# A change to a kernel

A Trainium2 kernel in Tile. Each change is traced through the code before it is run; then its result is given, and at the end why.

## The inputs

From the reference program:

~~~python
D_MODEL = 1024
BATCH = 1
SEQ = 1024
DEPTH = 1
N_RET_HEADS = 4
RET_QK_DIM = 128
RET_V_DIM = 2 * RET_QK_DIM
RET_QK_W = N_RET_HEADS * RET_QK_DIM
RET_V_W = N_RET_HEADS * RET_V_DIM
CHUNK = 128
ROPE_BASE = 10000.0
POOL_WINDOWS = (2, 4, 8, 16)
POOL_GROUPS = len(POOL_WINDOWS)
POOL_GROUP_DIM = 128
POOL_W = POOL_GROUPS * POOL_GROUP_DIM
D_FF = 4 * D_MODEL
IN_COLS = 2 * RET_QK_W + 2 * RET_V_W + POOL_W + 2 * D_MODEL
EPS = 1e-6
kernel_name = "hybrid_retention_pool_gated_block"
_drawn_inputs = setup_inputs
def setup_inputs(seed: int = 0) -> dict:
    key = jax.random.key(seed)
    ks = jax.random.split(key, 16)
    L = DEPTH
    f32 = jnp.float32
    def nrm(k, shape, fan_in):
        return jax.random.normal(k, shape, f32) * (fan_in ** -0.5)
    def gain(k, shape):
        return 1.0 + 0.02 * jax.random.normal(k, shape, f32)
    return {
        "x": jax.random.normal(ks[0], (BATCH, SEQ, D_MODEL), f32),
        "ln_mix": gain(ks[1], (L, D_MODEL)),
        "w_in": nrm(ks[2], (L, D_MODEL, IN_COLS), D_MODEL),
        "b_gate": 0.02 * jax.random.normal(ks[3], (L, 2 * D_MODEL), f32),
        "gn_gain": gain(ks[4], (L, RET_V_W)),
        "w_ret_up": nrm(ks[5], (L, RET_V_W, D_MODEL), RET_V_W),
        "pool_w": nrm(ks[6], (L, POOL_GROUPS, POOL_GROUP_DIM, POOL_GROUP_DIM), POOL_GROUP_DIM),
        "pool_scale": gain(ks[7], (L, POOL_W)),
        "w_pool_up": nrm(ks[8], (L, POOL_W, D_MODEL), POOL_W),
        "w_o": nrm(ks[9], (L, D_MODEL, D_MODEL), D_MODEL),
        "ln_mlp": gain(ks[10], (L, D_MODEL)),
        "w_up": nrm(ks[11], (L, D_MODEL, D_FF), D_MODEL),
        "w_down": nrm(ks[12], (L, D_FF, D_MODEL), D_FF),
        "ln_final": gain(ks[13], (D_MODEL,)),
    }
def setup_inputs(seed=0):
    import zlib
    import numpy as np
    out = dict(_drawn_inputs(seed))
    spreads = {}
    factors = {'ln_mix': 3.295,
     'b_gate': 8.0,
     'gn_gain': 30.74,
     'pool_scale': 23.947,
     'ln_mlp': 12.996,
     'ln_final': 7.477}
    for name, (base, spread) in spreads.items():
        noise = np.random.default_rng([zlib.crc32(name.encode()), seed]).standard_normal(out[name].shape)
        drawn = base * np.exp(spread * noise) if base else spread * noise
        out[name] = __import__('jax').numpy.asarray(drawn.astype(out[name].dtype))
    for name, factor in factors.items():
        out[name] = (out[name] * factor).astype(out[name].dtype)
    return out
~~~

## The kernel

This version passes the check below.

~~~python
from contextlib import ExitStack
import numpy as np
import concourse.bass as bass
import concourse.tile as tile
from concourse import mybir
from concourse._compat import with_exitstack
from concourse.masks import make_identity
F32 = mybir.dt.float32
F32R = mybir.dt.float32r
AF = mybir.ActivationFunctionType
ALU = mybir.AluOpType
PSUM = bass.MemoryType.PSUM
P = 128
D = 1024
S = 1024
KT = D // P
TT = S // P
HALF = 512
NH = 4
DK = 128
DV = 256
CH = 128
WINDOWS = (2, 4, 8, 16)
DFF = 4096
NF = DFF // P
NJ = NF // 2
NLAST = 4
BUILD = ((0,), (1,), (2, 3), ())
BESIDE = {
    1: ("pool", 0), 3: ("pool", 1), 4: ("ret", 0), 5: ("pool", 2),
    6: ("ret", 1), 7: ("pool", 3), 8: ("ret", 2), 9: ("ret", 3),
}
EPS = 1e-6
GAMMA = [1.0 - 2.0 ** (-5.0 - h) for h in range(NH)]
V_LNM, V_GNG, V_BG, V_PSC, V_LNL, V_LNF, V_N = 0, 8, 16, 32, 36, 44, 52
@with_exitstack
def block_kernel(ctx: ExitStack, tc: tile.TileContext, a: dict, out: bass.AP):
    nc = tc.nc
    ctx.enter_context(nc.allow_low_precision("float32 operands are carried as exact pairs"))
    consts = ctx.enter_context(tc.tile_pool(name="consts", bufs=1))
    apool = ctx.enter_context(tc.tile_pool(name="apool", bufs=1))
    wpool = ctx.enter_context(tc.tile_pool(name="wpool", bufs=4))
    rpool = ctx.enter_context(tc.tile_pool(name="rpool", bufs=2))
    stat = ctx.enter_context(tc.tile_pool(name="stat", bufs=2))
    pmm = ctx.enter_context(tc.tile_pool(name="pmm", bufs=5, space=PSUM))
    paux = ctx.enter_context(tc.tile_pool(name="paux", bufs=3, space=PSUM))
    nc.scalar.preload_act_table_set("sigmoid_and_others")
    idle = apool.tile([P, HALF], mybir.dt.bfloat16, tag="a", name="idle", bufs=5)
    nc.vector.memset(idle, 0.0)
    awake = pmm.tile([P, HALF], F32, tag="mm", name="awake")
    for i in range(12):
        nc.tensor.matmul(awake, idle[:, :P], idle, start=True, stop=True)
    ident = consts.tile([P, P], F32, name="ident")
    make_identity(nc, ident)
    ones = consts.tile([P, 2], F32, name="ones")
    nc.gpsimd.memset(ones, 1.0)
    nhalf = consts.tile([P, 4], F32, name="nhalf")
    nc.gpsimd.memset(nhalf, -0.5)
    vec = consts.tile([P, V_N], F32, name="vec")
    decays = consts.tile([P, 3, NH], F32, name="decays")
    mask = consts.tile([P, NH, CH], F32, tag="mask", name="mask")
    corr = consts.tile([P, 4, 16], F32, name="corr")
    BUFS = {"h": 16, "r": 16, "a": 5, "e": 4}
    def a_tile(tag, name, dtype=F32, shape=(P, S)):
        return apool.tile(list(shape), dtype, tag=tag, name=name, bufs=BUFS[tag])
    def pair_tile(tag, name):
        return a_tile(tag, name, F32R, (P, 2, HALF))
    def mm_bank(name):
        return pmm.tile([P, HALF], F32, tag="mm", name=name)
    def aux_bank(name):
        return paux.tile([P, HALF], F32, tag="aux", name=name)
    def w_tile(name, dtype=F32R):
        return wpool.tile([P, 2 * S], dtype, tag="w", name=name)
    def load_raw(src, name):
        raw = rpool.tile([P, S], F32, tag="raw", name=f"raw_{name}")
        nc.sync.dma_start(raw, src)
        return raw
    def split_weights(raw, hi, lo, on_vector=False):
        if on_vector:
            nc.vector.tensor_copy(hi, raw)
        else:
            nc.scalar.activation(hi, raw, AF.Copy)
        nc.vector.tensor_tensor(lo, raw, hi.bitcast(F32), ALU.subtract)
    def load_split(src, hi, lo, name):
        split_weights(load_raw(src, name), hi, lo)
    def load_piece(src, name, cols=P, raw=None, on_vector=False):
        w = w_tile(name)
        raw = raw if raw is not None else load_raw(src, name)
        split_weights(raw, w[:, :S], w[:, S:], on_vector)
        return w.rearrange("p (s k j) -> p s k j", s=2, j=cols)
    def load_wide(src, name, raws=None):
        whi, wlo = w_tile(name + "_hi"), w_tile(name + "_lo")
        for i in range(2):
            sl = slice(i * S, (i + 1) * S)
            raw = raws[i] if raws else load_raw(src[i], f"{name}_{i}")
            split_weights(raw, whi[:, sl], wlo[:, sl])
        return [w.rearrange("p (k j) -> p k j", j=256) for w in (whi, wlo)]
    PASSES = ((0, 0), (0, 1), (1, 0))
    def product(ps, nk, stationary, moving):
        n = nk * len(PASSES)
        i = 0
        for k in range(nk):
            for sa, sb in PASSES:
                nc.tensor.matmul(
                    ps, stationary(k, sa), moving(k, sb), start=i == 0, stop=i == n - 1
                )
                i += 1
    def feature_major(ps, w, x, half, nk=KT, j0=0):
        product(
            ps, nk,
            lambda k, s: w[:, s, k, j0 : j0 + P],
            lambda k, s: x[k][half][:, s, :],
        )
    def split_pair(dst, src):
        nc.scalar.activation(dst[:, 0, :], src, AF.Copy)
        nc.vector.tensor_tensor(dst[:, 1, :], src, dst[:, 0, :].bitcast(F32), ALU.subtract)
    def split_scaled(dst, ps, scale):
        nc.scalar.activation(dst[:, 0, :], ps, AF.Copy, scale=scale)
        nc.vector.scalar_tensor_tensor(
            dst[:, 1, :], ps, scale, dst[:, 0, :].bitcast(F32), ALU.mult, ALU.subtract
        )
    def rstd_of(ssq, name, n):
        tag = f"rstd_{name}" if name[0] == "a" else "rstd"
        rstd = stat.tile([P, n], F32, tag=tag, name=f"rstd_{name}")
        if name[0] == "z":
            nc.scalar.activation(rstd, ssq, AF.Copy, scale=1.0 / D, bias=EPS)
        else:
            nc.vector.tensor_scalar(rstd, ssq, 1.0 / D, EPS, ALU.mult, ALU.add)
        nc.gpsimd.tensor_tensor(rstd, rstd, nhalf[:, :n], ALU.pow)
        return rstd
    def spread(rstd, n, name):
        ps = aux_bank(f"spread_{name}")
        for t in range(n):
            nc.tensor.transpose(
                ps[:, t * P : (t + 1) * P], rstd[:, t : t + 1].to_broadcast([P, P]), ident
            )
        return ps[:, : n * P]
    def token_rstd(sums, name):
        n = sums[0].shape[1] // P
        ps = aux_bank(f"sums_{name}")
        for t in range(n):
            for i, part in enumerate(sums):
                nc.tensor.matmul(
                    ps[:, t : t + 1], part[:, t * P : (t + 1) * P], ones[:, :1],
                    start=i == 0, stop=i == len(sums) - 1,
                )
        return spread(rstd_of(ps[:, :n], name, n), n, name)
    dram = ctx.enter_context(tc.tile_pool(name="dram", bufs=1, space=bass.MemoryType.DRAM))
    def dram_tile(name, shape):
        return dram.tile(list(shape), F32, name=name)
    def pair_dram(name, n):
        return dram_tile(name, (n, P, 2, HALF))
    def store_pair(dst, t):
        nc.gpsimd.dma_start(dst, t.bitcast(F32))
    def load_pair(t, src):
        nc.sync.dma_start(t.bitcast(F32), src)
    B11, B21, B22, T1, T2, T3, T4 = range(7)
    def seven(name, src, moving, done, late=False, after=None, tags="a"):
        raw = w_tile(f"raw_{name}", F32)
        nc.sync.dma_start(raw, src)
        raw = raw.rearrange("p (b j) -> p b j", b=4)
        a11, a12, a22, a21 = (raw[:, i, :] for i in range(4))
        tmp = w_tile(f"tmp_{name}", F32).rearrange("p (b j) -> p b j", b=4)
        p1, u2, u4, s3 = (tmp[:, i, :] for i in range(4))
        s1, s2, s4 = a21, a11, a12
        ws = {}
        def stationary(x, src, *adds):
            for dst, u, v in adds:
                nc.vector.tensor_tensor(dst, u, v, ALU.add)
            ws[x] = pair_tile(tags[len(ws) % len(tags)], f"w{x}_{name}")
            split_pair(ws[x], src)
        def mult(ps, x, ks=range(4), start=True):
            for k in ks:
                for n, (sa, sb) in enumerate(PASSES):
                    nc.tensor.matmul(
                        ps, ws[x][:, sa, k * P : (k + 1) * P], moving[x][k][:, sb, :],
                        start=start and k == 0 and n == 0, stop=k == 3 and n == 2,
                        skip_group_check=not start,
                    )
        X, Y = mm_bank(f"ps_X{name}"), aux_bank(f"ps_Y{name}")
        Z, V = mm_bank(f"ps_Z{name}"), mm_bank(f"ps_V{name}")
        groups = {
            B11: (X, (a11,)),
            T2: (Y, (s2, (s3, a11, a21), (s1, a21, a22), (s2, s1, a11))),
            T1: (Z, (s1,)),
            T3: (V, (s3,)),
        }
        rest = range(4)
        if late:
            rest = (3,)
            for x, (ps, made) in groups.items():
                stationary(x, *made)
                mult(ps, x, range(3))
        def opening(x):
            ps, made = groups[x]
            if not late:
                stationary(x, *made)
            mult(ps, x, rest)
        def closing(ps, x, *made):
            stationary(x, *made)
            mult(ps, x, start=False)
        opening(B11)
        nc.scalar.activation(p1, X, AF.Copy)
        opening(T2)
        nc.vector.tensor_tensor(u2, p1, Y, ALU.subtract)
        closing(X, B21, a12)
        done(0, 0, X)
        if after:
            after()
        opening(T1)
        nc.vector.tensor_tensor(u4, u2, Z, ALU.add)
        opening(T3)
        done(1, 1, V, u4)
        closing(Z, B22, s4, (s4, a12, s2))
        done(0, 1, Z, u2)
        closing(V, T4, a22)
        done(1, 0, V, u2)
    def moving_blocks(lo, hi):
        l0, l1 = lo[:, :HALF], lo[:, HALF:]
        h0, h1 = hi[:, :HALF], hi[:, HALF:]
        yield B11, l0
        nc.vector.tensor_tensor(l0, l0, l1, ALU.subtract)
        yield T1, l0
        nc.vector.tensor_tensor(l1, h1, l1, ALU.subtract)
        yield T3, l1
        yield B22, h1
        nc.vector.tensor_tensor(h1, h1, l0, ALU.add)
        yield T2, h1
        yield B21, h0
        nc.vector.tensor_tensor(h0, h1, h0, ALU.subtract)
        yield T4, h0
    xT = a["xT"].rearrange("(k p) t -> p k t", p=P)
    hT = [[None, None] for _ in range(KT)]
    nc.scalar.dma_start(vec, a["vec"])
    raw_q = rpool.tile([P, S], F32, tag="raw", name="raw_w_qT0")
    xt = [[None] * (KT // 2) for _ in range(2)]
    def load_xT(half, pairs=range(KT // 2)):
        for kp in pairs:
            xt[half][kp] = a_tile("r", f"xT{half}_{kp}", shape=(P, 2, HALF))
            nc.sync.dma_start(
                xt[half][kp], xT[:, 2 * kp : 2 * kp + 2, half * HALF : (half + 1) * HALF]
            )
    xs = []
    def load_x(half):
        for t in range(4 * half, 4 * half + 4):
            xs.append(a_tile("r", f"x_{t}"))
            nc.sync.dma_start(xs[t], a["x"][t * P : (t + 1) * P, :])
    xt[0][0] = a_tile("r", "xT0_0", shape=(P, 2, HALF))
    nc.sync.dma_start(raw_q[:, :HALF], a["w_fm"][0][:, :HALF])
    nc.scalar.dma_start(xt[0][0][:, 0, :], xT[:, 0, :HALF])
    nc.sync.dma_start(xt[0][0][:, 1, :], xT[:, 1, :HALF])
    load_xT(0, (1,))
    nc.sync.dma_start(raw_q[:, HALF:], a["w_fm"][0][:, HALF:])
    raw_k = load_raw(a["w_fm"][4], "w_kT0")
    load_xT(0, (2, 3))
    load_xT(1)
    R1 = a_tile("a", "R1")
    load_x(0)
    cosT, sinT = a_tile("r", "cosT"), a_tile("r", "sinT")
    nc.sync.dma_start(cosT, a["cosT"])
    nc.sync.dma_start(sinT, a["sinT"])
    raw_q1 = load_raw(a["w_fm"][1], "w_qT1")
    load_x(1)
    raw_v = [load_raw(a["w_v"][0][0], "w_v0_0")]
    raw_v.append(load_raw(a["w_v"][0][1], "w_v0_1"))
    for t, name in ((mask, "mask"), (decays, "decays"), (corr, "corr")):
        nc.sync.dma_start(t, a[name])
    def gained_half(half, ks=range(KT)):
        for k in ks:
            hT[k][half] = pair_tile("h", f"hT{k}_{half}")
            split_scaled(
                hT[k][half], xt[half][k // 2][:, k % 2, :], vec[:, V_LNM + k : V_LNM + k + 1]
            )
    w_q = w_tile("w_qT0").rearrange("p (s n) -> p s n", s=2)
    for sl in (slice(0, HALF), slice(HALF, S)):
        split_weights(raw_q[:, sl], w_q[:, 0, sl], w_q[:, 1, sl], on_vector=True)
        if sl.start == 0:
            gained_half(0, range(4))
    w_first = {"qT0": w_q.rearrange("p s (k j) -> p s k j", j=P)}
    w_first["kT0"] = load_piece(None, "w_kT0", raw=raw_k)
    gained_half(0, range(4, KT))
    gained_half(1)
    w_first["qT1"] = load_piece(None, "w_qT1", raw=raw_q1)
    rstd1 = []
    for half in range(2):
        sl = slice(half * HALF, (half + 1) * HALF)
        ssq = stat.tile([P, 4], F32, tag="ssq", name=f"ssq_a{half}")
        for t in range(4):
            xh = xs[half * 4 + t]
            nc.scalar.activation(xh, xh, AF.Square, accum_out=ssq[:, t : t + 1])
        rstd1.append(rstd_of(ssq, f"a{half}", 4))
        nc.vector.tensor_copy(R1[:, sl], spread(rstd1[half], 4, f"a{half}"))
        nc.vector.tensor_tensor(cosT[:, sl], cosT[:, sl], R1[:, sl], ALU.mult)
        nc.vector.tensor_tensor(sinT[:, sl], sinT[:, sl], R1[:, sl], ALU.mult)
    def rotary(*wanted):
        ws, dsts = {}, {}
        for col, name in wanted:
            w = w_first.pop(name, None)
            ws[name] = w if w is not None else load_piece(a["w_fm"][col], f"w_{name}")
            dsts[name] = a_tile("r", name)
        order = [(name, half) for half in range(2) for _, name in wanted]
        for name, half in order:
            dst = dsts[name]
            sl = slice(half * HALF, (half + 1) * HALF)
            ps = mm_bank(f"ps_{name}_{half}")
            feature_major(ps, ws[name], hT, half)
            tmp = a_tile("r", f"rot_{name}_{half}", shape=(P, HALF))
            nc.vector.tensor_tensor(dst[:, sl], ps, cosT[:, sl], ALU.mult)
            nc.vector.tensor_tensor(tmp[64:, :], ps[:64, :], sinT[:64, sl], ALU.mult)
            nc.vector.tensor_tensor(tmp[:64, :], ps[64:, :], sinT[64:, sl], ALU.mult)
            nc.vector.tensor_tensor(dst[:, sl], dst[:, sl], tmp, ALU.add)
        return [dsts[name] for _, name in wanted]
    def values(h):
        w = load_wide(a["w_v"][h], f"w_v{h}", raw_v if h == 0 else None)
        v = []
        for pr in range(TT // 2):
            vt = a_tile("r", f"v{h}_{pr}", F32R, (P, 2, 2, DV))
            ps = mm_bank(f"ps_v{h}_{pr}")
            half = pr // 2
            for i in range(2):
                c0 = (pr % 2 * 2 + i) * P
                product(
                    ps[:, i * DV : (i + 1) * DV], KT,
                    lambda k, s: hT[k][half][:, s, c0 : c0 + P],
                    lambda k, s: w[s][:, k, :],
                )
            for i in range(2):
                t = pr % 2 * 2 + i
                split_scaled(
                    vt[:, :, i, :], ps[:, i * DV : (i + 1) * DV], rstd1[half][:, t : t + 1]
                )
            v.append(vt)
        return v
    def exact(ps, lhs, rhs, start=True, stop=True):
        for n, (sa, sb) in enumerate(PASSES):
            nc.tensor.matmul(
                ps, lhs(sa), rhs(sb), start=start and n == 0, stop=stop and n == len(PASSES) - 1
            )
    retn_dram = dram_tile("retn_dram", (KT, P, S))
    def retain(h, qT, kT, v):
        kz, scm = [], []
        for half in range(2):
            ps = aux_bank(f"ps_kt{h}_{half}")
            for t in range(4):
                c = half * 4 + t
                nc.tensor.transpose(
                    ps[:, t * CH : (t + 1) * CH], kT[:, c * CH : (c + 1) * CH], ident
                )
            kz.append(pair_tile("r", f"kz{h}_{half}"))
            split_scaled(kz[half], ps, decays[:, 0, h : h + 1])
            ps = aux_bank(f"ps_s{h}_{half}")
            for t in range(4):
                c = half * 4 + t
                sl = slice(c * CH, (c + 1) * CH)
                nc.tensor.matmul(
                    ps[:, t * CH : (t + 1) * CH], kT[:, sl], qT[:, sl], start=True, stop=True
                )
            pc = ps.rearrange("p (c i) -> p c i", i=CH)
            nc.vector.tensor_tensor(
                pc, pc, mask[:, h : h + 1, :].to_broadcast([P, 4, CH]), ALU.mult
            )
            scm.append(pair_tile("r", f"scm{h}_{half}"))
            split_pair(scm[half], ps)
        def chunk(pairs, c):
            return lambda s: pairs[c // 4][:, s, c % 4 * CH : (c % 4 + 1) * CH]
        def v_of(c):
            return lambda s: v[c // 2][:, s, c % 2, :]
        qp = [pair_tile("r", f"qp{h}_{i}") for i in range(2)]
        for i in range(2):
            split_pair(qp[i], qT[:, i * HALF : (i + 1) * HALF])
        st = a_tile("r", f"st{h}", shape=(P, 4, DV))
        sp = []
        decay = float(GAMMA[h] ** CH)
        for pr in range(4):
            ps = aux_bank(f"ps_kv{h}_{pr}")
            sp.append(a_tile("r", f"sp{h}_{pr}", F32R, (P, 2, 2, DV)))
            for c in range(pr * 2, min(pr * 2 + 2, TT - 1)):
                i = c % 2
                pc = ps[:, i * DV : (i + 1) * DV]
                exact(pc, chunk(kz, c), v_of(c))
                new = st[:, c % 4, :]
                if c == 0:
                    nc.vector.tensor_copy(new, pc)
                else:
                    nc.vector.scalar_tensor_tensor(
                        new, st[:, (c - 1) % 4, :], decay, pc, ALU.mult, ALU.add
                    )
                split_pair(sp[pr][:, :, i, :], new)
        def st_of(c):
            return lambda s: sp[(c - 1) // 2][:, s, (c - 1) % 2, :]
        rn = []
        for half in range(2):
            rt = a_tile("a", f"rn{h}_{half}", shape=(P, 4, DV))
            bst = stat.tile([P, 4, 6], F32, tag="bst", name=f"bst{h}_{half}", bufs=2)
            mv = stat.tile([P, 4, 2], F32, tag="mv", name=f"mv{h}_{half}", bufs=2)
            rs = stat.tile([P, 4], F32, tag="rs", name=f"rs{h}_{half}", bufs=2)
            for pr in range(2):
                ps = aux_bank(f"ps_ret{h}_{half}_{pr}")
                for i in range(2):
                    c = half * 4 + pr * 2 + i
                    pc = ps[:, i * DV : (i + 1) * DV]
                    exact(pc, chunk(scm, c), v_of(c), stop=c == 0)
                    if c > 0:
                        exact(pc, chunk(qp, c), st_of(c), start=False)
                nc.scalar.activation(
                    rt[:, 2 * pr : 2 * pr + 2, :].rearrange("p c e -> p (c e)"), ps, AF.Copy
                )
            for t in range(4):
                nc.vector.bn_stats(bst[:, t, :], rt[:, t, :])
                nc.vector.bn_aggr(mv[:, t, :], bst[:, t, :])
            nc.vector.tensor_scalar(
                rs, mv[:, :, 1], decays[:, 2, h : h + 1], EPS, ALU.mult, ALU.add
            )
            nc.gpsimd.tensor_tensor(rs, rs, nhalf, ALU.pow)
            nc.vector.tensor_scalar(rs, rs, decays[:, 1, h : h + 1], None, ALU.mult)
            nb = stat.tile([P, 4], F32, tag="nb", name=f"nb{h}_{half}", bufs=2)
            nc.vector.scalar_tensor_tensor(nb, mv[:, :, 0], -1.0, rs, ALU.mult, ALU.mult)
            for t in range(4):
                nc.scalar.activation(
                    rt[:, t, :], rt[:, t, :], AF.Identity,
                    bias=nb[:, t : t + 1], scale=rs[:, t : t + 1],
                )
            rn.append(rt)
        return rn
    def transposed(h, rn):
        for e in range(2):
            dst = a_tile("a", f"retn{h}_{e}")
            for half in range(2):
                ps = aux_bank(f"ps_rt{h}_{e}_{half}")
                for t in range(4):
                    nc.tensor.transpose(
                        ps[:, t * P : (t + 1) * P], rn[half][:, t, e * P : (e + 1) * P], ident
                    )
                nc.scalar.activation(dst[:, half * HALF : (half + 1) * HALF], ps, AF.Copy)
            nc.gpsimd.dma_start(retn_dram[2 * h + e], dst)
    ORDER = (B11, T2, T1, T3, B21, B22, T4)
    hx_dram = pair_dram("hx_dram", 28)
    def mixed_blocks(k):
        blocks = []
        for f in (k, k + 4):
            xf = a_tile("e", f"xf{f}")
            nc.gpsimd.dma_start(xf, a["xT"][f * P : (f + 1) * P, :])
            nc.vector.scalar_tensor_tensor(
                xf, xf, vec[:, V_LNM + f : V_LNM + f + 1], R1, ALU.mult, ALU.mult
            )
            blocks.append(xf)
        for x, src in moving_blocks(*blocks):
            t = pair_tile("e", f"hs{x}_{k}")
            split_pair(t, src)
            store_pair(hx_dram[4 * ORDER.index(x) + k], t)
    q, k, v = [None] * NH, [None] * NH, [None] * NH
    q[0], k[0] = rotary((0, "qT0"), (NH, "kT0"))
    (q[1],) = rotary((1, "qT1"))
    v[0] = values(0)
    for h in range(NH):
        n = h + 1
        if n < NH:
            if n > 1:
                (q[n],) = rotary((n, f"qT{n}"))
            (k[n],) = rotary((NH + n, f"kT{n}"))
        rn = retain(h, q[h], k[h], v[h])
        if n < NH:
            transposed(h, rn)
        if n < NH:
            v[n] = values(n)
        for i in BUILD[h]:
            mixed_blocks(i)
    yp_dram = pair_dram("yp_dram", 8)
    u_dram = dram_tile("u_dram", (4, P, S))
    def pool_input(g):
        w = load_piece(a["w_fm"][8 + g], f"w_pu{g}")
        u = a_tile("e", f"u{g}")
        for half in range(2):
            sl = slice(half * HALF, (half + 1) * HALF)
            ps = mm_bank(f"ps_pu{g}_{half}")
            feature_major(ps, w, hT, half)
            nc.vector.tensor_tensor(u[:, sl], ps, R1[:, sl], ALU.mult)
        nc.gpsimd.dma_start(u_dram[g], u)
    def pool(g):
        win = WINDOWS[g]
        cur = u = load_raw(u_dram[g], f"u{g}")
        two = [a_tile("e", f"win{g}_{i}") for i in range(min(2, win // 2))]
        step = 1
        while step < win:
            nx = two[(step.bit_length() - 1) % 2]
            nc.vector.tensor_copy(nx[:, :step], cur[:, :step])
            nc.vector.tensor_tensor(nx[:, step:], cur[:, step:], cur[:, : S - step], ALU.add)
            cur = nx
            step *= 2
        nc.vector.tensor_tensor(cur[:, :16], cur[:, :16], corr[:, g, :], ALU.mult)
        nc.vector.scalar_tensor_tensor(cur, cur, 1.0 / win, u, ALU.mult, ALU.subtract)
        pw = consts.tile([P, 2, P], F32R, tag="mask", name=f"pw{g}")
        pw_raw = rpool.tile([P, P], F32, tag="raw", name=f"pw_raw{g}")
        nc.sync.dma_start(pw_raw, a["pool_w"][:, g * P : (g + 1) * P])
        split_pair(pw, pw_raw)
        for half in range(2):
            pooled = pair_tile("e", f"pooled{g}_{half}")
            split_pair(pooled, cur[:, half * HALF : (half + 1) * HALF])
            ps = aux_bank(f"ps_pw{g}_{half}")
            exact(ps, lambda s: pw[:, s, :], lambda s: pooled[:, s, :])
            dst = pair_tile("e", f"yps{g}_{half}")
            split_scaled(dst, ps, vec[:, V_PSC + g : V_PSC + g + 1])
            store_pair(yp_dram[2 * g + half], dst)
    hx = [[None] * 4 for _ in range(7)]
    for g in range(4):
        pool_input(g)
    for i, x in enumerate(ORDER):
        for k in range(4):
            hx[x][k] = pair_tile("h" if x in (B11, B21, B22) else "r", f"hx{x}_{k}")
            load_pair(hx[x][k], hx_dram[4 * i + k])
    transposed(NH - 1, rn)
    ret_dram = dram_tile("ret_dram", (KT, P, S))
    sg_dram = dram_tile("sg_dram", (2 * KT, P, S))
    gng = stat.tile([P, 2, KT], F32, tag="gng", name="gng", bufs=1)
    for m in range(2):
        nc.vector.tensor_scalar(
            gng[:, m, :], vec[:, V_GNG : V_GNG + KT], -1.0 if m else 1.0, None, ALU.mult
        )
    def mixer_unit(i, late=False, after=None):
        swish = i < 4
        f0 = i if swish else (i - 4) // 4 * KT + i % 4
        tiles = (f0, f0 + 4)
        o = [a_tile("h", f"mx{i}_{f}") for f in tiles]
        if swish:
            for m, f in enumerate(tiles):
                nc.gpsimd.dma_start(o[m], retn_dram[f])
        left = [2, 2]
        def done(m, half, ps, add=None):
            sl = slice(half * HALF, (half + 1) * HALF)
            dst, f = o[m][:, sl], tiles[m]
            sign = -1.0 if m else 1.0
            y = ps
            if swish:
                t = rpool.tile([P, 2, HALF], F32, tag="raw", name=f"sw{f}_{half}")
                z, sig = t[:, 0, :], t[:, 1, :]
            else:
                z = dst
            if add is not None:
                nc.vector.tensor_tensor(z, add, ps, ALU.add)
                y = z
            if swish:
                nc.scalar.activation(sig, y, AF.Sigmoid, scale=sign)
                nc.vector.scalar_tensor_tensor(
                    dst, dst, gng[:, m, f : f + 1], sig, ALU.mult, ALU.mult
                )
                nc.vector.tensor_tensor(dst, dst, y, ALU.mult)
            else:
                nc.scalar.activation(
                    dst, y, AF.Sigmoid, scale=sign, bias=vec[:, V_BG + f : V_BG + f + 1]
                )
            left[m] -= 1
            if not left[m]:
                nc.gpsimd.dma_start(ret_dram[f] if swish else sg_dram[f], o[m])
        seven(f"mx{i}", a["w_mix"][i], hx, done, late=late, after=after)
    rx_dram = pair_dram("rx_dram", 28)
    rx = [[None] * 4 for _ in range(7)]
    def ret_blocks(k):
        blocks = []
        for f in (k, k + 4):
            r = rpool.tile([P, S], F32, tag="raw", name=f"r{f}")
            nc.sync.dma_start(r, ret_dram[f])
            blocks.append(r)
        for x, src in moving_blocks(*blocks):
            t = pair_tile("e", f"rs{x}_{k}")
            split_pair(t, src)
            store_pair(rx_dram[4 * ORDER.index(x) + k], t)
    def load_rx():
        for i, x in enumerate(ORDER):
            for k in range(4):
                rx[x][k] = pair_tile("h" if x in (B11, T1, B22) else "r", f"rx{x}_{k}")
                load_pair(rx[x][k], rx_dram[4 * i + k])
    for i in range(12):
        mixer_unit(i, late=i == 0, after=load_rx if i == 11 else None)
        if i in BESIDE:
            step, n = BESIDE[i]
            (pool if step == "pool" else ret_blocks)(n)
    m_dram = dram_tile("m_dram", (KT, P, S))
    def ret_unit(i, after=None):
        tiles = (i, i + 4)
        o = [a_tile("h", f"m{f}") for f in tiles]
        for m, f in enumerate(tiles):
            nc.gpsimd.dma_start(o[m], sg_dram[f])
        left = [2, 2]
        def done(m, half, ps, add=None):
            dst, y = o[m][:, half * HALF : (half + 1) * HALF], ps
            if add is not None:
                y = rpool.tile([P, HALF], F32, tag="raw", name=f"yr{tiles[m]}_{half}")
                nc.vector.tensor_tensor(y, add, ps, ALU.add)
            nc.vector.scalar_tensor_tensor(
                dst, y, -1.0 if m else 1.0, dst, ALU.mult, ALU.mult
            )
            left[m] -= 1
            if not left[m]:
                nc.gpsimd.dma_start(m_dram[tiles[m]], o[m])
        seven(f"ret{i}", a["w_ret"][i], rx, done, late=i == 0, after=after)
    ypT = []
    def load_pooled():
        for i in range(8):
            y = pair_tile("r", f"ypT{i}")
            load_pair(y, yp_dram[i])
            ypT.append(y)
    for i in range(4):
        ret_unit(i, after=load_pooled if i == 3 else None)
    ypT = [ypT[i : i + 2] for i in range(0, 8, 2)]
    mixT = []
    for f in range(KT):
        if f % 2 == 0:
            w = load_piece(a["w_pool"][f // 2], f"w_po{f}", cols=256)
        sm = w_tile(f"sm{f}", F32).rearrange("p (i t) -> p i t", i=2)
        nc.sync.dma_start(sm[:, 0, :], sg_dram[KT + f])
        nc.sync.dma_start(sm[:, 1, :], m_dram[f])
        pairs = []
        for half in range(2):
            y, m = (sm[:, i, half * HALF : (half + 1) * HALF] for i in range(2))
            ps = mm_bank(f"ps_yp{f}_{half}")
            feature_major(ps, w, ypT, half, nk=4, j0=(f % 2) * P)
            nc.vector.tensor_tensor(y, y, ps, ALU.mult)
            nc.vector.tensor_tensor(m, m, y, ALU.add)
            dst = pair_tile("h", f"mixT{f}_{half}")
            split_pair(dst, m)
            pairs.append(dst)
        mixT.append(pairs)
    x1_dram = dram_tile("x1_dram", (KT, P, S))
    act_dram = [dram_tile(f"act_dram{i}", (NJ, P, 2, HALF)) for i in range(3)]
    act_dram.append(dram_tile("act_dram3", (NJ, P, HALF)))
    sums2 = a_tile("a", "sums2", shape=(P, 2, HALF))
    def add_squares(sums, src, first, name, spare=None):
        if first:
            nc.scalar.activation(sums, src, AF.Square)
        else:
            sq = (spare or mm_bank)(f"sq_{name}")[:, : src.shape[1]]
            nc.scalar.activation(sq, src, AF.Square)
            nc.vector.tensor_tensor(sums, sums, sq, ALU.add)
    h2 = [[None] * 4 for _ in range(7)]
    for k in range(4):
        x1, gained = {}, {}
        order = [(f, half) for f in (k, k + 4) for half in range(2)]
        if k == 3:
            order = [(f, half) for half in range(2) for f in (k, k + 4)]
        ws = {}
        for f, half in order:
            if f not in ws:
                x1[f] = a_tile("a", f"x1_{f}")
                nc.gpsimd.dma_start(x1[f], a["xT"][f * P : (f + 1) * P, :])
                ws[f] = load_piece(a["w_o"][f], f"w_o{f}")
                gained[f] = a_tile("r", f"gained{f}")
            sl = slice(half * HALF, (half + 1) * HALF)
            ps = mm_bank(f"ps_o{f}_{half}")
            feature_major(ps, ws[f], mixT, half)
            nc.vector.tensor_tensor(x1[f][:, sl], x1[f][:, sl], ps, ALU.add)
            add_squares(sums2[:, half, :], x1[f][:, sl], f == 0, f"{f}_{half}")
            nc.scalar.activation(
                gained[f][:, sl], x1[f][:, sl], AF.Copy,
                scale=vec[:, V_LNL + f : V_LNL + f + 1],
            )
        for f in (k, k + 4):
            nc.gpsimd.dma_start(x1_dram[f], x1[f])
        for x, src in moving_blocks(gained[k], gained[k + 4]):
            h2[x][k] = pair_tile("r" if k < 2 else "h", f"mv{x}_{k}")
            split_pair(h2[x][k], src)
    R2 = a_tile("a", "R2")
    for half in range(2):
        sl = slice(half * HALF, (half + 1) * HALF)
        nc.vector.tensor_copy(R2[:, sl], token_rstd([sums2[:, half, :]], f"b{half}"))
    def up(j):
        o = [a_tile(t, f"act{i}_{j}", shape=(P, 2, HALF)) for i, t in enumerate("rrhh")]
        b11, t2, b21, t1, t3, b22, t4 = (o[i // 2][:, i % 2, :] for i in range(7))
        R = [R2[:, :HALF], R2[:, HALF:]]
        def squared_relu(dst, src, half, op):
            nc.vector.scalar_tensor_tensor(dst, src, 0.0, R[half], op, ALU.mult)
            nc.scalar.activation(dst, dst, AF.Square)
        def done(m, half, ps, add=None):
            dst = ((b11, t3), (b21, b22))[m][half]
            if add is not None:
                nc.vector.tensor_tensor(dst, add, ps, ALU.add)
            squared_relu(dst, ps if add is None else dst, half, ALU.min if m else ALU.max)
            if (m, half) == (0, 1):
                nc.vector.tensor_tensor(t1, b11, t3, ALU.subtract)
                nc.vector.tensor_tensor(t3, b22, t3, ALU.subtract)
                nc.vector.tensor_tensor(t2, b22, t1, ALU.add)
                nc.gpsimd.dma_start(act_dram[0][j], o[0])
                nc.gpsimd.dma_start(act_dram[2][j], o[2])
            if (m, half) == (1, 0):
                nc.vector.tensor_tensor(t4, t2, b21, ALU.subtract)
                nc.gpsimd.dma_start(act_dram[1][j], o[1])
                nc.gpsimd.dma_start(act_dram[3][j], t4)
        seven(
            f"up{j}", a["w_up"][j], h2, done, late=j == 0,
            after=begin_down if j == NJ - 1 else None, tags="ae",
        )
    outT = out.rearrange("(f p) t -> f p t", p=P)
    UNITS = range(4)
    T0, TH = slice(0, HALF), slice(HALF, S)
    x1 = [None] * KT
    def load_x1(i):
        t = w_tile(f"x1b_{i}", F32).rearrange("p (h t) -> p h t", h=2)
        nc.vector.tensor_copy(t[:, :, :1], pu[i][:, 1:, :1].to_broadcast([P, 2, 1]))
        for h in range(2):
            x1[i + 4 * h] = t[:, h, :]
            nc.sync.dma_start(t[:, h, :], x1_dram[i + 4 * h])
    def load_row(j, name):
        t = a_tile("r", name)
        nc.sync.dma_start(t, a["w_down"][j * P : (j + 1) * P, :])
        return t[:, :HALF], t[:, HALF:]
    halves = {}
    def load_half(j, c, name):
        if j % 2 == 0:
            halves[c] = a_tile("r", f"{name}_{j}", shape=(P, 2, HALF))
            for i in range(2):
                nc.sync.dma_start(
                    halves[c][:, i, :],
                    a["w_down"][(j + i) * P : (j + i + 1) * P, c * HALF : (c + 1) * HALF],
                )
        return halves[c][:, j % 2, :]
    def load_act(i, j):
        t = a_tile("r", f"ad{i}_{j}", shape=(P, 2, HALF))
        nc.sync.dma_start(t, act_dram[i][j])
        return t[:, 0, :], t[:, 1, :]
    def row_sums(j, name):
        t = rpool.tile([P, 2, HALF], F32, tag="raw", name=f"{name}{j}")
        return t[:, 0, :], t[:, 1, :]
    def pair(src, name):
        t = pair_tile("h", name)
        split_pair(t, src)
        return t
    def add(dst, x, y):
        nc.vector.tensor_tensor(dst, x, y, ALU.add)
    def operands_a(j):
        (a11, a21), a22 = load_row(j, f"wa_lo{j}"), load_half(j + NJ, 1, "wa_hi")
        b11, t2 = load_act(0, j)
        first = pair(a11, f"da11_{j}"), pair(b11, f"db11_{j}")
        s1, s2 = row_sums(j, "sa")
        add(s1, a21, a22)
        add(s2, s1, a11)
        return first, (pair(s2, f"ds2_{j}"), pair(t2, f"dt2_{j}"))
    def operands_b(j):
        (a12, a22), a21 = load_row(j + NJ, f"wb_hi{j}"), load_half(j, 1, "wb_lo")
        b21, t1 = load_act(1, j)
        first = pair(a12, f"da12_{j}"), pair(b21, f"db21_{j}")
        s1, _ = row_sums(j, "sb")
        add(s1, a21, a22)
        return first, (pair(s1, f"ds1_{j}"), pair(t1, f"dt1_{j}"))
    def operands_c(j):
        (a11, a21), (a12, a22) = load_row(j, f"wc_lo{j}"), load_row(j + NJ, f"wc_hi{j}")
        t3, b22 = load_act(2, j)
        s3, s4 = row_sums(j, "sc")
        add(s3, a11, a21)
        first = pair(s3, f"ds3_{j}"), pair(t3, f"dt3_{j}")
        add(s4, a12, a22)
        add(s4, s4, s3)
        return first, (pair(s4, f"ds4_{j}"), pair(b22, f"db22_{j}"))
    t4s = {}
    def operands_d(j):
        a22 = load_half(j + NJ, 1, "wd_hi")
        if j % 2 == 0:
            t4s[0] = a_tile("r", f"ad3_{j}", shape=(P, 2, HALF))
            for i in range(2):
                nc.sync.dma_start(t4s[0][:, i, :], act_dram[3][j + i])
        return ((pair(a22, f"da22_{j}"), pair(t4s[0][:, j % 2, :], f"dt4_{j}")),)
    plan = [(ops, j) for ops in (operands_a, operands_b, operands_c, operands_d) for j in range(NJ)]
    ready = []
    def prepare(n):
        while len(ready) < min(n, len(plan)):
            ops, j = plan[len(ready)]
            ready.append(ops(j))
    def begin_down():
        prepare(2)
    for j in range(NJ):
        up(j)
    def step(banks, wx, j, start=True, units=UNITS, c0=0, n=HALF):
        w, x = wx
        for i in units:
            for m, (sa, sb) in enumerate(PASSES):
                nc.tensor.matmul(
                    banks[i][:, c0 : c0 + n], w[:, sa, i * P : (i + 1) * P],
                    x[:, sb, c0 : c0 + n],
                    start=start and j == 0 and m == 0, stop=j == NJ - 1 and m == 2,
                    skip_group_check=not start,
                )
    def four(name, tag="mm"):
        first = [mm_bank(f"{name}0")]
        return first + [(mm_bank if tag == "mm" else aux_bank)(f"{name}{i}") for i in range(1, 4)]
    sums_all = a_tile("a", "sums3")
    def spare(name):
        return a_tile("h", name, shape=(P, HALF))
    def run(n, j, first, second=None, start=(True, True)):
        prepare(n + 3)
        for banks, wx, st in zip((first, second), ready[n], start):
            step(banks, wx, j, start=st)
        ready[n] = None
    def sweep(s, *args, then=None, **kw):
        for j in range(NJ):
            run(s * NJ + j, j, *args, **kw)
            if then:
                then(j)
    X, Y = four("ps_dnX"), four("ps_dnY", "aux")
    sweep(0, X, Y)
    pu = [a_tile("a", f"pu{i}", shape=(P, 2, HALF)) for i in UNITS]
    p1, u2 = [t[:, 0, :] for t in pu], [t[:, 1, :] for t in pu]
    u4s = [a_tile("e", f"u4_{i}", shape=(P, 2, HALF)) for i in range(2)]
    u4 = [u4s[i // 2][:, i % 2, :] for i in UNITS]
    for i in UNITS:
        nc.scalar.activation(p1[i], X[i], AF.Copy)
    for i in UNITS:
        nc.vector.tensor_tensor(u2[i], p1[i], Y[i], ALU.subtract)
    Z = four("ps_dnZ", "aux")
    def residual(j):
        if j % 2 == 0 and j < 8:
            load_x1(j // 2)
        if j % 2 == 1 and 2 < j < 11:
            i = j // 2 - 1
            add(x1[i][:, TH], x1[i][:, TH], u2[i])
            y = x1[i + 4][:, T0]
            nc.vector.tensor_tensor(y, y, u2[i], ALU.subtract)
    sweep(1, X, Z, start=(False, True), then=residual)
    for i in UNITS:
        add(x1[i][:, T0], x1[i][:, T0], X[i])
    V = four("ps_dnV")
    for i in UNITS:
        add(u4[i], u2[i], Z[i])
    def second_residual(j):
        if j < 4:
            add_squares(sums_all[:, T0], x1[j][:, T0], j == 0, f"z0_{j}", spare)
            y = x1[j + 4][:, TH]
            nc.vector.tensor_tensor(y, y, u4[j], ALU.subtract)
    sweep(2, V, Z, start=(True, False), then=second_residual)
    for i in UNITS:
        y = x1[i + 4][:, TH]
        nc.vector.tensor_tensor(y, y, V[i], ALU.subtract)
    for i in UNITS:
        add(x1[i][:, TH], x1[i][:, TH], Z[i])
    for f in range(KT):
        add_squares(sums_all[:, TH], x1[f][:, TH], f == 0, f"z1_{f}", spare)
    gained = {}
    def gain(f, tokens):
        half, i = tokens is TH, f // 2
        if f % 2 == 0:
            gained[half, i] = a_tile("r", f"o{int(half)}_{i}", shape=(P, 2, HALF))
        nc.scalar.activation(
            gained[half, i][:, f % 2, :], x1[f][:, tokens], AF.Copy,
            scale=vec[:, V_LNF + f : V_LNF + f + 1],
        )
    def finish(i, t0, n, R3):
        o = gained[t0 >= HALF, i][:, :, t0 % HALF : t0 % HALF + n]
        nc.vector.tensor_tensor(
            o, o, R3.rearrange("p (o t) -> p o t", o=1).to_broadcast([P, 2, n]), ALU.mult
        )
        nc.sync.dma_start(
            outT[2 * i : 2 * i + 2, :, t0 : t0 + n].rearrange("f p t -> p f t"), o
        )
    def normalize(j):
        if j < 4:
            gain(2 * j, TH)
            gain(2 * j + 1, TH)
        if j == 3:
            R3 = token_rstd([sums_all[:, TH]], "z1")
            for i in UNITS:
                finish(i, HALF, HALF, R3)
        if 4 <= j < 8:
            gain(j - 4, T0)
    for j in range(NJ - NLAST):
        run(3 * NJ + j, j, V, start=(False,))
        normalize(j)
    prepare(len(plan))
    def last(i, c0, n):
        for j in range(NJ - NLAST, NJ):
            step(V, ready[3 * NJ + j][0], j, start=False, units=(i,), c0=c0, n=n)
        y = x1[i + 4][:, c0 : c0 + n]
        nc.vector.tensor_tensor(y, y, V[i][:, c0 : c0 + n], ALU.subtract)
    for c0 in (0, 256):
        c = slice(c0, c0 + 256)
        for i in UNITS:
            last(i, c0, 256)
            x = x1[i + 4][:, c]
            sq = spare(f"sq_z0_{i + 4}_{c0}")[:, :256]
            nc.scalar.activation(sq, x, AF.Square)
            if i < 3:
                add(sums_all[:, c], sums_all[:, c], sq)
            f = i + 4
            if f % 2 == 0 and c0 == 0:
                gained[False, f // 2] = a_tile("r", f"o0_{f // 2}", shape=(P, 2, HALF))
            nc.scalar.activation(
                gained[False, f // 2][:, f % 2, c], x, AF.Copy,
                scale=vec[:, V_LNF + f : V_LNF + f + 1],
            )
        ps = token_rstd([sums_all[:, c], sq], f"z0_{c0}")
        for i in UNITS:
            finish(i, c0, 256, ps)
def _tables():
    f32 = np.float32
    half = DK // 2
    inv = (f32(10000.0) ** (-np.arange(half, dtype=f32) * f32(2.0) / f32(DK))).astype(f32)
    ang = (np.arange(S, dtype=f32)[:, None] * inv[None, :]).astype(np.float64)
    cos, sin = np.cos(ang).T, np.sin(ang).T
    cosT = np.concatenate([cos, cos], 0).astype(f32)
    sinT = np.concatenate([sin, -sin], 0).astype(f32)
    mask = np.zeros((P, NH, CH), np.float64)
    decays = np.zeros((P, 3, NH), np.float64)
    i = np.arange(CH, dtype=np.float64)
    for h, g in enumerate(GAMMA):
        mask[:, h] = np.where(i[None, :] >= i[:, None], g ** -(i[:, None] + 1.0), 0.0)
        xi = g ** (i + 1.0) * DK ** -0.5
        decays[:, 0, h] = g ** (CH - 1.0 - i)
        decays[:, 1, h] = xi
        decays[:, 2, h] = xi * xi
    corr = np.ones((P, 4, 16), f32)
    for g, w in enumerate(WINDOWS):
        for t in range(w):
            corr[:, g, t] = w / (t + 1.0)
    return {
        "cosT": cosT, "sinT": sinT, "mask": mask.astype(f32),
        "decays": decays.astype(f32), "corr": corr,
    }
def _pieces(w, cols):
    k, n = w.shape[0] // P, w.shape[1] // cols
    return np.ascontiguousarray(
        w.reshape(k, P, n, cols).transpose(2, 1, 0, 3)
    )
def _wide(w):
    n = w.shape[1] // 256
    return np.ascontiguousarray(
        w.reshape(2, 4, P, n, 256).transpose(3, 0, 2, 1, 4).reshape(n, 2, P, S)
    )
def _units(w, first, second):
    k = w.reshape(2, 4, P, -1, P)
    blocks = [k[0][..., first, :], k[1][..., first, :], k[1][..., second, :], k[0][..., second, :]]
    return np.ascontiguousarray(np.stack(blocks).transpose(3, 2, 0, 1, 4)).reshape(-1, P, 2 * S)
def _columns(v):
    return np.asarray(v).reshape(-1, P).T
def kernel(**inputs):
    import concourse.bacc as bacc
    from concourse.bass_utils import run_bass_kernel_spmd as run
    i = {k: np.asarray(v) for k, v in inputs.items()}
    w_in = i["w_in"][0]
    fm = np.concatenate([w_in[:, :1024], w_in[:, 2048:]], axis=1)
    arrays = {
        "x": i["x"][0],
        "vec": np.concatenate(
            [_columns(i[n][0]) for n in ("ln_mix", "gn_gain", "b_gate", "pool_scale", "ln_mlp")]
            + [_columns(i["ln_final"])],
            axis=1,
        ),
        "xT": i["x"][0].T,
        "w_fm": _pieces(
            np.concatenate([fm[:, :1024], fm[:, 2048:2560]], axis=1), P
        ).reshape(-1, P, S),
        "w_mix": np.concatenate(
            [_units(fm[:, n * P : (n + KT) * P], np.arange(4), np.arange(4, 8)) for n in (8, 20, 28)]
        ),
        "w_v": _wide(w_in[:, 1024:2048]),
        "w_ret": _units(i["w_ret_up"][0], np.arange(4), np.arange(4, 8)),
        "pool_w": i["pool_w"][0].transpose(1, 0, 2).reshape(P, -1),
        "w_pool": _pieces(i["w_pool_up"][0], 256).reshape(-1, P, S),
        "w_o": _pieces(i["w_o"][0], P).reshape(-1, P, S),
        "w_up": _units(i["w_up"][0], np.arange(NJ), np.arange(NJ, NF)),
        "w_down": i["w_down"][0],
    }
    arrays.update(_tables())
    arrays = {f"in_{k}_dram": np.ascontiguousarray(v) for k, v in arrays.items()}
    nc = bacc.Bacc("TRN2", target_bir_lowering=False, num_devices=1)
    aps = {
        k[3:-5]: nc.dram_tensor(k, v.shape, mybir.dt.from_np(v.dtype), kind="ExternalInput").ap()
        for k, v in arrays.items()
    }
    out = nc.dram_tensor("out_0_dram", (D, S), F32, kind="ExternalOutput").ap()
    with tile.TileContext(nc, schedule_with_timeline_sim=True) as tc:
        block_kernel(tc, aps, out)
    r = run(nc, [arrays], core_ids=[0])
    return r.results[0]["out_0_dram"].T.reshape(1, S, D)
~~~

## The check

Each version is built for the chip and then run in the instruction-level simulator with its race detector on. The run must end, and the outputs must be finite and agree with the reference within bounds. A version can fail by a data race, a semaphore race, a deadlock, NaN or inf, wrong values, a read of memory that it has not written, or a refusal by the build. The simulator fills memory that was never written with NaN and refuses most reads of bytes that still belong to an earlier tile. Tile gives a tile its slot at its first write; tiles of one tag take their slots in the order in which the code first writes them, while other ready work may be reordered; a deadlock over slots is found when the kernel is built.

## Change 1, to the kernel above

~~~diff
--- before.py
+++ after.py
@@ -439,6 +439,7 @@
         blocks = []
         for f in (k, k + 4):
             xf = a_tile("e", f"xf{f}")
+            nc.vector.tensor_copy(xf[:, :1], R1[:, S - 1 :])
             nc.gpsimd.dma_start(xf, a["xT"][f * P : (f + 1) * P, :])
             nc.vector.scalar_tensor_tensor(
                 xf, xf, vec[:, V_LNM + f : V_LNM + f + 1], R1, ALU.mult, ALU.mult
@@ -506,7 +507,7 @@
         pool_input(g)
     for i, x in enumerate(ORDER):
         for k in range(4):
-            hx[x][k] = pair_tile("h" if x in (B11, B21, B22) else "r", f"hx{x}_{k}")
+            hx[x][k] = pair_tile("rrrrhhh"[i], f"hx{x}_{k}")
             load_pair(hx[x][k], hx_dram[4 * i + k])
     transposed(NH - 1, rn)
     ret_dram = dram_tile("ret_dram", (KT, P, S))
@@ -567,7 +568,7 @@
     def load_rx():
         for i, x in enumerate(ORDER):
             for k in range(4):
-                rx[x][k] = pair_tile("h" if x in (B11, T1, B22) else "r", f"rx{x}_{k}")
+                rx[x][k] = pair_tile("errrhhh"[i], f"rx{x}_{k}")
                 load_pair(rx[x][k], rx_dram[4 * i + k])
     for i in range(12):
         mixer_unit(i, late=i == 0, after=load_rx if i == 11 else None)
@@ -594,21 +595,30 @@
                 nc.gpsimd.dma_start(m_dram[tiles[m]], o[m])
         seven(f"ret{i}", a["w_ret"][i], rx, done, late=i == 0, after=after)
     ypT = []
+    w_po, parts = {}, {}
+    def pool_weights(f):
+        w_po[f] = load_piece(a["w_pool"][f // 2], f"w_po{f}", cols=256)
+    def merge_parts(f):
+        parts[f] = w_tile(f"sm{f}", F32).rearrange("p (i t) -> p i t", i=2)
+        nc.sync.dma_start(parts[f][:, 0, :], sg_dram[KT + f])
+        nc.sync.dma_start(parts[f][:, 1, :], m_dram[f])
     def load_pooled():
         for i in range(8):
-            y = pair_tile("r", f"ypT{i}")
+            y = pair_tile("er"[i // 4], f"ypT{i}")
             load_pair(y, yp_dram[i])
             ypT.append(y)
+        pool_weights(0)
+        merge_parts(0)
     for i in range(4):
         ret_unit(i, after=load_pooled if i == 3 else None)
     ypT = [ypT[i : i + 2] for i in range(0, 8, 2)]
     mixT = []
     for f in range(KT):
-        if f % 2 == 0:
-            w = load_piece(a["w_pool"][f // 2], f"w_po{f}", cols=256)
-        sm = w_tile(f"sm{f}", F32).rearrange("p (i t) -> p i t", i=2)
-        nc.sync.dma_start(sm[:, 0, :], sg_dram[KT + f])
-        nc.sync.dma_start(sm[:, 1, :], m_dram[f])
+        if f > 0 and f % 2 == 0:
+            pool_weights(f)
+        if f > 0:
+            merge_parts(f)
+        w, sm = w_po[f - f % 2], parts[f]
         pairs = []
         for half in range(2):
             y, m = (sm[:, i, half * HALF : (half + 1) * HALF] for i in range(2))
~~~

### Trace

1. The hunks, in order.
- a: `mixed_blocks` gains a VectorE copy of `R1[:, S - 1 :]` into `xf[:, :1]` (tag "e") ahead of the DMA that fills `xf`.
- b: `hx` tags become `"rrrrhhh"[i]` over `ORDER`.
- c: `rx` tags become `"errrhhh"[i]`.
- d: `ypT0..3` move to tag "e", `ypT4..7` stay on "r"; `w_po0` and `sm0` (tag "w", 4 slots; tag "raw", 2 slots) are loaded inside `load_pooled`, the `after` of `ret_unit(3)`.
- e: the merge loop takes `w` from `w_po[f - f % 2]` and `sm` from `parts[f]`.

`BUFS` is unchanged: h 16, r 16, a 5, e 4. No tile grows and no PSUM tile is added.

2. Hunk a. Both operands are [128, 1] float32 in SBUF from partition 0. `R1[:, sl]` is written for both halves in the `rstd1` loop, so column 1023 exists before `mixed_blocks(0)`. The DMA then overwrites all of `xf`, and Tile orders the two writes of one tile. The copy is now the first write, so VectorE takes the slot. For k = 0 the "e" order is xf0, xf4, hs B11, T1, T3, B22, T2, B21, T4. xf0 lives until T2 is formed (`h1 + l0`), xf4 until T4 is split. The first four `hs` tiles use the other two slots, each freed by its `store_pair`; the later ones may take xf0's as well. The values are untouched.

3. Hunk b. `ORDER = (B11, T2, T1, T3, B21, B22, T4)`. Before: h held B11, B21, B22 (12), r held T2, T1, T3, T4 (16). After: r holds B11, T2, T1, T3 (16), h holds B21, B22, T4 (12). Is r free of tiles read later? `cosT`, `sinT`, q, k, v and the `retain` tiles are last read by `retain(3)`; `rn` is tag "a". The h loads wait for `hT`, last read in `pool_input(3)`, which precedes them. `mixer_unit` adds two `o` tiles on h: 14 of 16. Counts are as before.

4. Hunk c, slots at `load_rx`. It runs in `seven("mx11")` after `opening(B11)`, `opening(T2)`, `closing(X, B21)` and `done(0, 0, X)`. Freed by then: hx B11, T2 (8 r), hx B21 (4 h). Writes in order:
- rx B11 takes 4 e; the last earlier "e" tiles are the `rs` tiles of `ret_blocks(3)` at i = 9, freed by their stores.
- rx T2, T1 take the 8 freed r slots.
- rx T3 waits for hx T1, read in `opening(T1)`.
- rx B21 takes h: live are hx B22, T4 (8) and two `o`, so 6 are free and 2 remain afterwards.
- rx B22 needs hx B22 released, at `closing(Z, B22, ...)`; rx T4 needs `o` or hx T4 released.

Does the rest of mx11 need anything behind these loads? It first writes `ws` (tag "a") and banks Z, V; `raw` and `tmp` were written earlier. Unit 11 has `swish` false, so no "raw" tile; the rest of it has no sync DMA, and its stores are on GpSimd. Nothing it needs queues behind the blocked loads.

5. `ret_unit`. r holds 12, e 4, h 12 plus `o` pairs: 14, or 16 with two units overlapping. `seven` uses `tags="a"`, so no "e" tile is asked for while rx B11 fills it. `yr` is tag "raw".

6. Hunk d, `ypT`. At `after` of ret3, rx B11 has had its last read in `opening(B11)`, so `ypT0..3` get the 4 e slots. `ypT4..7` join 12 rx tiles on r: 16 at most. The next "e" tile is in `up(0)` with `tags="ae"`, after the merge loop has read `ypT` for the last time. `yp_dram[0..7]` is stored by `pool(0..3)` at i = 1, 3, 5, 7.

7. Hunk d, tag "w". Order of first writes: raw_ret0, tmp_ret0, ..., raw_ret3, tmp_ret3, w_po0, sm0, sm1, w_po2. Is four enough at `after`? Live: raw_ret3, tmp_ret3, w_po0, sm0, exactly 4. w_po0 and sm0 take the slots of raw_ret2 and tmp_ret2, last read in ret2 by `closing(V, T4, a22)` and `done(1, 0, V, u2)`. Nothing else on "w" is written before ret3 ends. Then sm1 takes a ret3 slot. In the loop, f = 2 needs w_po2 and sm2 while w_po0 and sm1 may live: 4, with sm0 released by f = 0. At f = 7: w_po6, sm6, sm7.

8. Hunk d, tag "raw". Order around ret3: ret2's last `yr` tiles, `raw_w_po0`, then yr7_1, yr3_1, yr7_0. `done(0, 0, X)` has `add` None and takes none. `raw_w_po0` is released after `split_weights` writes w_po0, which needs only a ret2 slot from step 7. The `yr` tiles therefore follow without a cycle. In the code the DMA of `raw_w_po0` comes after eight `ypT` loads, whose slots depend only on work before `after`.

9. Moved reads in `merge_parts(0)`. `sg_dram[KT + 0]` is `sg_dram[8]`. For `mixer_unit(8)`: `f0 = (8 - 4) // 4 * 8 + 0 = 8`, tiles (8, 12), stored when `left[0]` reaches 0. `m_dram[0]` is stored in `ret_unit(0)`, tiles (0, 4), after `done(0, 1, Z, u2)`. Both writes precede the read in the code, and both are `dram` pool tiles that Tile tracks. Ret3's later stores to `m_dram[3]` and `m_dram[7]` touch other bytes; if tracked per whole tile, they wait on the sm0 load, which needs nothing that ret3 does past `after`. The reads of `m_dram[3]` and `[7]` stay in the loop after ret3.

10. Hunk e. f = 0, 1 use `w_po[0]` from `w_pool[0]`, with `j0` 0 and 128; f = 4, 5 use `w_po[4]` from `w_pool[2]`; f = 7 uses `w_po[6]` from `w_pool[3]`, `j0` 128. This is the earlier mapping. `parts[f]` is set for 0 in `load_pooled` and for 1..7 in the loop. `ypT.append` runs before `ypT` is regrouped. `mixT` needs 16 h slots: rx B21, B22, T4 and the `m` tiles are all released by the end of ret3, whose remaining work first-writes no h tile.

11. Weighing. The arithmetic is the same, and every moved read has an earlier writer. The tight places are tag "w" with exactly four live tiles at ret3's `after`, and tag "e" passing from four rx B11 tiles to four `ypT` tiles. The riskiest new access is the load into `parts[0]`, the fourth "w" tile; it is closed by `done(1, 0, V, u2)` of ret2, which frees tmp_ret2 with no dependence on later work. A slot deadlock from reordering is the residual risk, and no cycle was found. The version is expected to pass.

Verdict before the run: it passes the check (chance of passing: 82 in 100).

### Result

The version deadlocked.

~~~text
DeadlockException: Deadlock detected!
Tile ypT0_5417 (needed by I-5418, InstDMACopy from kernel.py::156) is waiting for a slot of tag 'e' of pool 'apool' (bufs=4); all of that tag's slots are held by rx0_0_4823, rx0_1_4825, rx0_2_4827, rx0_3_4829.
Tile mx11_15_4764 (needed by I-4910, InstTensorTensor from kernel.py::540) is waiting for a slot of tag 'h' of pool 'apool' (bufs=16); all of that tag's slots are held by hx6_0_2940, hx6_1_2942, hx6_2_2944, hx6_3_2946, rx1_0_4855, rx1_1_4857, rx1_2_4859, rx1_3_4861, rx2_0_4863, rx2_1_4865, rx2_2_4867, rx2_3_4869, rx6_0_4871, rx6_1_4873, rx6_2_4875, rx6_3_4877.
Tile yr4_0_5081 (needed by I-5082, InstTensorTensor from kernel.py::589) is waiting for a slot of tag 'raw' of pool 'rpool' (bufs=2); all of that tag's slots are held by yr0_1_5062, yr4_1_5043.
Tile ps_Vret1_5095 (needed by I-5166, InstMatmult from kernel.py::175) is waiting for a slot of tag 'mm' of pool 'pmm' (bufs=5); all of that tag's slots are held by ps_Vmx11_4771, ps_Vret0_4960, ps_Xret0_4957, ps_Xret1_5092, ps_Zret1_5094.
Tile tmp_ret2_5226 (needed by I-5247, InstTensorTensor from kernel.py::169) is waiting for a slot of tag 'w' of pool 'wpool' (bufs=4); all of that tag's slots are held by raw_ret2_5224, tmp_mx11_4767, tmp_ret0_4956, tmp_ret1_5091.
If the tiles on a line above must be live at the same time, raise bufs= for their tag or give some of them another tag.
  line 976, in kernel: with tile.TileContext(nc, schedule_with_timeline_sim=True) as tc:
~~~

## Trying a fix

The `mx11_15` line is the root. Unit 11 is not `swish`, so `o[1]` gets its slot only at `done(1, 1, V, u4)`, after `load_rx`; step 4 counted it as already live. The tag string `"errrhhh"` puts rx B21, B22 and T4 (rx1, rx2, rx6) on "h" ahead of it: 12 slots. The other four are hx6, which hunk b moved to "h". They stay until `closing(V, T4, a22)`, and that must follow `done(1, 1, V, u4)`, the reader of V that needs `mx11_15`. The other four lines are downstream waits. One repair is to leave "h" a slot without needing hx T4. Tag "r" has four: its four hx groups end with `opening(T3)`, and rx uses only twelve. Moving rx T4 there keeps both moves to "e" and the early loads.

~~~diff
--- before.py
+++ after.py
@@ -569,5 +569,5 @@
         for i, x in enumerate(ORDER):
             for k in range(4):
-                rx[x][k] = pair_tile("errrhhh"[i], f"rx{x}_{k}")
+                rx[x][k] = pair_tile("errrhhr"[i], f"rx{x}_{k}")
                 load_pair(rx[x][k], rx_dram[4 * i + k])
     for i in range(12):
~~~

On "h", hx T4, rx B21 and rx B22 now make 12, leaving room for `mx11_11` and `mx11_15`. On "r", rx T4 completes 16 and waits only for hx T3, which `opening(T3)` frees without `mx11_15`. In ret3, T2 is read before `after`, so `ypT4..7` find four slots. The remaining risk is a second cycle hidden behind this one, mainly on "w", where w_po0 and sm0 bring the count to exactly four. Chance of passing: 88 in 100.

The patched version passed the check.

The run confirms that moving rx T4 to "r" ends the deadlock and that no second fault follows in the check; that the other four message lines were all downstream is borne out only in that they went too. The patched version was not run on a chip. The patch cures the fault and gives up one part of hunk c, rx T4 on "h". Hunk b could instead exchange the tags of hx T3 and T4, which is untested.

## Why change 1 failed

The deciding rule comes from the check's description: a tile gets its slot at its first write, and tiles of one tag are first written in code order. A late first write therefore queues behind every prefetched tile of its tag.

In the kernel before the change, the `hx` tiles left on "h" at `load_rx` were B22. `closing(Z, B22, ...)` frees them without needing the second `o` tile, so that tile always got a slot.

On a chip. The build stops while the instructions are being ordered, so no program exists and nothing reaches a chip.

The trace in hindsight. Step 4 went wrong. It counted "hx B22, T4 (8) and two `o`, so 6 are free", but at `after` only `done(0, 0, X)` has run, so one `o` tile is written and 7 are free. It then listed what mx11 still first-writes as "`ws` (tag "a") and banks Z, V" and left out `o[1]`. It saw that `swish` is false, yet `if swish:` guards the only early write of `o[m]`. "Nothing it needs queues behind the blocked loads" is therefore false.

Step 3's "Counts are as before" is true, but a count does not show when the holders are released. Step 11 named "w" and "e" as the tight tags and omitted "h". The patched version passed with those two as the change had left them.

To carry over. When a change moves tiles between pool tags around a prefetch placed mid-unit, count each tile from its first write and list the tiles of that tag the unit still has to write after the prefetch. Then check that enough of the old holders can be released without those late tiles.
